# A change to a kernel

A Trainium2 kernel in raw Bass. Each change is traced through the code before it is run; then its result is given, and at the end why.

## The inputs

From the reference program:

~~~python
D_MODEL = 1024
BATCH = 1
SEQ = 256
DEPTH = 2
GRID_W = 64
CTX_LEN = 256
ROPE_THETA = 10000.0
NORM_EPS = 1e-6
SUBLN_EPS = 1e-5
LN_EPS = 1e-5
Q_BLOCK = 128
A_GROUPS = 8
A_WIDTH = D_MODEL // 2
A_GROUP_DIM = A_WIDTH // A_GROUPS
A_CHUNK = 128
B_HEADS = 4
B_HEAD_DIM = 64
B_V_DIM = 2 * B_HEAD_DIM
B_WIDTH = B_HEADS * B_V_DIM
B_QK = B_HEADS * 2 * B_HEAD_DIM
EVEN_IN = 3 * A_WIDTH + 2 * B_QK + 2 * B_WIDTH
EVEN_MIX = A_WIDTH + B_WIDTH
EVEN_SPLITS = (A_WIDTH, 2 * A_WIDTH, 3 * A_WIDTH, 3 * A_WIDTH + B_QK,
               3 * A_WIDTH + 2 * B_QK, 3 * A_WIDTH + 2 * B_QK + B_WIDTH)
C_HEADS = 8
C_NOPE = 128
C_ROPE = 64
C_V = 128
C_Q_RANK = 256
C_KV_RANK = 128
C_WIDTH = C_HEADS * C_V
ODD_IN = C_Q_RANK + C_KV_RANK + C_ROPE + C_WIDTH
ODD_SPLITS = (C_Q_RANK, C_Q_RANK + C_KV_RANK, C_Q_RANK + C_KV_RANK + C_ROPE)
N_EVEN = (DEPTH + 1) // 2
N_ODD = DEPTH // 2
F32 = jnp.float32
GLA_HEADS = 4
GLA_VW = D_MODEL // 2
GLA_DV = GLA_VW // GLA_HEADS
GLA_LORA = 16
def setup_inputs(seed=0):
    out = dict(first_inputs(seed))
    for name, value in second_inputs(seed + 1).items():
        if name != "x":
            out[name + "_2"] = value
    return out
def setup_inputs(seed=0):
    import zlib
    import numpy as np
    out = dict(_drawn_inputs(seed))
    spreads = {}
    factors = {'norm_w': 4.775,
     'ada_b': 3.534,
     'a_bs': 7.172,
     'a_ln_w': 7.886,
     'a_ln_b': 8.0,
     'b_lq1': 4.838,
     'b_lk1': 2.781,
     'b_lq2': 200.0,
     'b_lk2': 4.395,
     'b_subln_w': 6.906,
     'c_q_norm_w': 8.0,
     'c_kv_norm_w': 8.0,
     'gla_a_b_2': 4.827,
     'gla_norm_g_2': 4.761,
     'rwkv_w2_2': 8.0,
     'rwkv_a0_2': 3.099,
     'rwkv_k_k_2': 3.323,
     'rwkv_lnx_g_2': 2.803,
     'rwkv_lnx_b_2': 4.949}
    for name, (base, spread) in spreads.items():
        noise = np.random.default_rng([zlib.crc32(name.encode()), seed]).standard_normal(out[name].shape)
        drawn = base * np.exp(spread * noise) if base else spread * noise
        out[name] = __import__('jax').numpy.asarray(drawn.astype(out[name].dtype))
    for name, factor in factors.items():
        out[name] = (out[name] * factor).astype(out[name].dtype)
    return out
~~~

## The kernel

This version passes the check below. Parts that the changes do not touch are left out, as marked.

~~~python
import math
from contextlib import ExitStack, contextmanager
import numpy as np
import concourse.bass as bass
from concourse import mybir
F32 = mybir.dt.float32
F32R = mybir.dt.float32r
BF16 = mybir.dt.bfloat16
U32 = mybir.dt.uint32
ALU = mybir.AluOpType
ACT = mybir.ActivationFunctionType
AX_X = mybir.AxisListType.X
P = 128
D = 1024
KC = D // P
T = 256
TC = 512
SLOT = 2048
SLOTS = 4
WB = SLOT // KC
PARTS = 4
PART = SLOT // PARTS
BANK = 512
BANKS = 8
A_W, A_G = 512, 8
B_H, B_D, B_V = 4, 64, 128
C_H, C_N, C_R, C_V, C_Q, C_KV = 8, 128, 64, 128, 256, 128
G_H, G_K, G_V, G_LORA, G_TAU = 4, 64, 128, 16, 16.0
# ... lines 29 to 49 left out
def constants():
    i = np.arange(P)
    tiles = lambda a: np.concatenate([a[:P], a[P:]], -1)
    parts = {
        "ident": np.eye(P),
        "ones": np.ones((P, P)),
        "headones": (i[:, None] // 64 == i[None, :] // 64) * 1.0,
# ... lines 57 to 62 stand in the diff
    parts["axcos"], parts["axsin"] = tiles(ca), tiles(sa)
    c, s = rope_tables(S_D)
    parts["cosA"], parts["sinA"] = tiles(c), tiles(s)
    c, s = rope_tables(I_D)
    parts["cosI"], parts["sinI"] = tiles(c), tiles(s)
# ... lines 68 to 71 left out
    at, off = {}, 0
    for name, a in parts.items():
        at[name] = (off, a.shape[1])
        off += a.shape[1]
    return np.concatenate(list(parts.values()), 1).astype(np.float32), at
def masks():
# ... lines 78 to 80 left out
    parts = {"before": chunk & (a < b), "upto": chunk & (a <= b)}
# ... lines 82 to 87 left out
    at, off = {}, 0
    for name, x in parts.items():
        at[name] = (off, x.shape[1])
        off += x.shape[1]
    return np.concatenate(list(parts.values()), 1).astype(np.uint32), at
CONST, CONST_AT = constants()
# ... lines 94 to 104 left out
ROW_AT, _o = {}, 0
for _n, _w in ROWS:
    ROW_AT[_n] = (_o, _w)
    _o += _w
NROWS = _o
class Steps:
    def __init__(self, sem):
        self.sem, self.n = sem, 0
    def step(self, ins):
        ins.then_inc(self.sem, 1)
        self.n += 1
        return self.n
    def settle(self, eng, n=None):
        eng.wait_ge(self.sem, self.n if n is None else n)
def spread(ap, axis, n):
    a = ap.unsqueeze(axis)
    shape = list(a.shape)
    shape[axis] = n
    return a.broadcast_to(shape)
class Core:
    def __init__(self, nc, ctx, dram):
# ... lines 126 to 128 left out
        self.ident = self.sb("ident", [P, P])
        self.cols = self.sb("cols", [P, COLS2])
        self.ring = [self.sb(f"ring{s}", [P, SLOT]) for s in range(SLOTS)]
        self.bank = [ctx.enter_context(nc.psum_tensor(f"bank{b}", [P, BANK], F32)) for b in range(BANKS)]
        self.landed = [self.sem(f"weights_landed{s}") for s in range(SLOTS)]
        self.filled = self.sem("bank_filled")
        self.drained = {"act": self.sem("act_drained"), "dve": self.sem("dve_drained")}
        self.nfilled = 0
        self.hi = [self.sb(f"w_hi{i}", [P, PART], F32R) for i in range(PARTS)]
        self.lo = [self.sb(f"w_lo{i}", [P, PART], F32R) for i in range(PARTS)]
        self.hi_ready, self.lo_ready, self.consumed = self.sem("w_hi_ready"), self.sem("w_lo_ready"), self.sem("w_consumed")
        self.nparts = 0
        self.split_ahead = 0
        self.ndrained = {"act": 0, "dve": 0}
# ... lines 143 to 148 left out
        self.free_at = []
        self.fed = 0
        self.taken = 0
    def sb(self, name, shape, dt=F32):
        self.made[name] = self.made.get(name, 0) + 1
        if self.made[name] > 1:
            name = f"{name}_{self.made[name]}"
        return self.ctx.enter_context(self.nc.sbuf_tensor(name, shape, dt))
# ... lines 157 to 162 left out
    def sem(self, name):
        return self.whole.enter_context(self.nc.semaphore(name))
    def col(self, name, i=0, n=1):
        o = COL_AT[name][0] + i
        return self.cols[:, o:o + n] if o < COLS2 else self.cols1[:, o - COLS2:o - COLS2 + n]
    def feed(self, sync, count):
        end = min(len(self.plan), self.taken_before + count + SLOTS)
        while self.fed < end:
            b = self.fed
            if b >= SLOTS:
                sync.wait_ge(*self.free_at[b - SLOTS])
            src, n = self.plan[b]
# ... lines 175 to 177 left out
            sync.dma_start(dst, src).then_inc(self.landed[b % SLOTS], 16)
            self.fed += 1
    def ask_root(self, dve, x, scale, eps, src=None):
        dve.tensor_scalar(x, x if src is None else src, scale, eps, ALU.mult, ALU.add).then_inc(self.radicand, 1)
# ... lines 182 to 191 left out
    def take(self, pe):
        b = self.taken
        pe.wait_ge(self.landed[b % SLOTS], 16 * (b // SLOTS + 1))
# ... lines 195 to 198 left out
class Fills:
    def __init__(self, k, owners):
        self.k, self.owners = k, owners
        self.base = k.nfilled
        self.dbase = dict(k.ndrained)
        seen = dict(self.dbase)
        self.count = []
        for o in owners:
            seen[o] += 1
            self.count.append((o, seen[o]))
        k.ndrained.update(seen)
    def bank(self, n):
        return self.k.bank[n % BANKS]
    def wait_free(self, pe, n):
        if n >= BANKS:
            owner, count = self.count[n - BANKS]
            pe.wait_ge(self.k.drained[owner], count)
    def wait_drained(self, eng, n):
        owner, count = self.count[n]
        eng.wait_ge(self.k.drained[owner], count)
    def fill(self, ins):
        ins.then_inc(self.k.filled, 1)
        self.k.nfilled += 1
    def wait_full(self, eng, n):
        eng.wait_ge(self.k.filled, self.base + n + 1)
# ... lines 224 to 246 stand in the diff
        act.wait_ge(k.landed[b % SLOTS], 16 * (b // SLOTS + 1))
        if g >= PARTS:
            act.wait_ge(k.consumed, g - PARTS + 1)
        act.activation(k.hi[g % PARTS][:, 0:n], src, ACT.Copy).then_inc(k.hi_ready, 1)
    def low(self, eng, h):
# ... lines 252 to 254 left out
        src, n = self.source(h)
        eng.wait_ge(k.hi_ready, g + 1)
        eng.tensor_tensor(k.lo[g % PARTS][:, 0:n], src, k.hi[g % PARTS][:, 0:n].bitcast(F32), ALU.subtract).then_inc(k.lo_ready, 1)
    def parts(self, pe, h):
        k, g, w = self.k, self.h0 + h, self.widths[h // PARTS]
        pe.wait_ge(k.hi_ready, g + 1)
        pe.wait_ge(k.lo_ready, g + 1)
# ... lines 262 to 265 left out
    def wait_done(self, eng, h):
        eng.wait_ge(self.k.consumed, self.h0 + h + 1)
class Ahead:
    def __init__(self, k):
        self.split = Split(k, [k.plan[k.taken][1] // KC], ahead=True)
        k.split_ahead = PARTS
    def high(self, act):
        for h in range(PARTS):
            self.split.high(act, h)
# ... lines 275 to 287 stand in the diff
                seen[owner(b, i)] += 1
            counts.append(dict(seen))
        k.ndrained.update(seen)
        if beside:
            beside.begin(counts, loaded, 16 * len(loads))
        @block.tensor
        def _(pe):
            if norm:
                norm.tensor(pe)
            for b in range(n):
# ... lines 298 to 303 stand in the diff
                    w = split.parts(pe, PARTS * b + part)
                    if norm and b == 0:
                        norm.wait_chunk(pe, KC // PARTS * (part + 1) - 1)
                    for i, (kind, arg) in enumerate(outs(b)):
# ... lines 308 to 322 left out
        def program(name, eng):
            act, low = name == "act", name == low_on
            if norm and act:
                norm.squares(eng)
            for b in range(-1, n):
                for h in range(PARTS * (b + 1), PARTS * (b + 2)):
                    if h < PARTS * n and act:
                        split.high(eng, h)
                    if h < PARTS * n and low:
                        split.low(eng, h)
                if norm and b == -1 and name != "pool":
                    (norm.scalar if act else norm.vector)(eng)
                if b >= 0 and name != "pool":
                    for i in range(len(outs(b))):
# ... lines 337 to 342 stand in the diff
        def _(act):
            program("act", act)
        @block.vector
# ... lines 346 to 348 left out
        def _(pool):
            program("pool", pool)
        @block.sync
# ... lines 352 to 358 stand in the diff
    if kind == "act":
        return eng.activation(dst, src, func)
    return eng.tensor_copy(dst, src)
def plan_columns(k, w, c0, c1):
    for c in range(c0, c1, WB):
        n = min(WB, c1 - c)
        k.plan.append((w.rearrange("(k p) n -> p k n", p=P)[:, :, c:c + n], KC * n))
def setup(k):
    nc, d = k.nc, k.d
    k.h = k.sb("residual", [P, KC, TC])
    k.ones = k.sb("ones", [P, P])
    k.cols1 = k.sb("cols1", [P, NCOLS - COLS2])
    loaded = k.sem("setup_loaded")
    with nc.Block() as block:
# ... lines 373 to 379 left out
        def _(act):
            o = CONST_AT["ident"][0]
            act.dma_start(k.ident[:, :], d["const"][:, o:o + P]).then_inc(loaded, 16)
            o = CONST_AT["ones"][0]
            act.dma_start(k.ones[:, :], d["const"][:, o:o + P]).then_inc(loaded, 16)
# ... lines 385 to 398 stand in the diff
            @block.scalar
            def _(act):
                k.act.step(act.activation(cond[:, :, :].rearrange("p k c -> p (k c)"), k.col("cond", 0, 16), ACT.Silu))
                k.act.settle(act)
                act.activation(parts[:, :, 0:2], cond[:, :, :], ACT.Copy).then_inc(ready, 1)
                for h in range(PARTS * n):
# ... lines 405 to 411 stand in the diff
                pe.wait_ge(ready, 2)
                for b in range(n):
                    if 2 <= b < KC + 2:
                        rms.sum(pe, b - 2)
                    if b >= MOD_BANKS:
                        pe.wait_ge(k.drained["dve"], k.ndrained["dve"] + b - MOD_BANKS + 1)
                    for part in range(PARTS):
                        hi, lo = split.parts(pe, PARTS * b + part)
                        for c in range(KC // PARTS):
                            cc = KC // PARTS * part + c
                            pe.matmul(k.bank[b % MOD_BANKS][0:4, 0:WB], parts[:, cc, :], hi[:, c, :], start=(cc == 0), stop=False,
                                      skip_group_check=True)
# ... lines 424 to 438 stand in the diff
                    if b < n:
                        for part in range(PARTS):
# ... lines 441 to 465 stand in the diff
        self.squared, self.summed, self.scaled, self.rounded, self.ready = (
            k.sem(f"{s}_{layer}") for s in ("squared", "summed", "scaled", "rounded", "normed"))
        self.rstd = rstd[:, 0:tokens]
    def square(self, act, c):
        act.activation(self.work[:, c, 0:self.tokens], self.k.h[:, c, 0:self.tokens], ACT.Square).then_inc(self.squared, 1)
    def sum(self, pe, c):
        pe.wait_ge(self.squared, c + 1)
        mm = pe.matmul(self.k.bank[7][:, 0:self.tokens], self.k.ones[:, :], self.work[:, c, 0:self.tokens], start=(c == 0), stop=(c == KC - 1))
        if c == KC - 1:
            mm.then_inc(self.summed, 1)
    def stats(self, dve):
        k = self.k
        dve.wait_ge(self.summed, 1)
        k.ask_root(dve, self.rstd, 1.0 / D, 1e-6, k.bank[7][:, 0:self.tokens])
# ... lines 480 to 486 stand in the diff
            k.root(act, self.rstd)
        done = []
        for c in range(KC + 1):
            if c < KC:
# ... lines 491 to 494 left out
                else:
                    for s in range(self.tokens // T):
                        o = self.work[:, c, s * T:s * T + T]
                        k.act.step(act.activation(o, o, ACT.Identity, bias=k.mod[:, self.layer, c, s:s + 1],
                                                  scale=k.mod[:, self.layer, 8 + c, s:s + 1]))
                done.append(k.act.n)
            if c >= 1:
                k.act.settle(act, done[c - 1])
                act.activation(self.out[0][:, c - 1, 0:self.tokens], self.work[:, c - 1, 0:self.tokens], ACT.Copy).then_inc(self.rounded, 1)
    def vector(self, dve):
        k, n = self.k, self.tokens
# ... lines 506 to 511 stand in the diff
            if c >= 2:
                dve.wait_ge(self.rounded, c - 1)
                dve.tensor_tensor(lo[:, c - 2, 0:n], self.work[:, c - 2, 0:n], hi[:, c - 2, 0:n].bitcast(F32), ALU.subtract).then_inc(self.ready, 1)
    def wait_chunk(self, pe, c):
        pe.wait_ge(self.ready, c + 1)
def alone(k, norm):
    with k.nc.Block() as block:
        k.begin()
        ahead = Ahead(k)
# ... lines 521 to 537 left out
class EarlySquares:
    def __init__(self, k, rms, name):
        self.k, self.rms = k, rms
        n = rms.tokens
        self.sq, self.acc = k.sb(f"sq_{name}", [P, 2, n]), k.sb(f"sq_acc_{name}", [P, n])
        self.squared, self.added = k.sem(f"chunks_squared_{name}"), k.sem(f"squares_added_{name}")
    def begin(self, counts, loaded, n_loaded):
        self.steps = self.k.dve.n
        self.drained = [c["dve"] for c in counts]
    def tensor(self, pe, b):
        if b < KC // 2:
            return
        k, bank = self.k, self.k.bank[7][:, 0:self.rms.tokens]
        pe.wait_ge(self.added, KC - 3)
        pe.matmul(bank, k.ones[:, :], self.acc[:, :], start=True, stop=False)
        for j in range(2):
            pe.wait_ge(self.squared, KC - 1 + j)
            mm = pe.matmul(bank, k.ones[:, :], self.sq[:, j, :], start=False, stop=j == 1)
        mm.then_inc(self.rms.summed, 1)
    def scalar(self, act, b):
        k, n = self.k, self.rms.tokens
        act.wait_ge(k.dve.sem, self.steps + n // T * (b + 1))
        act.wait_ge(k.drained["dve"], self.drained[b])
        if b:
            act.wait_ge(self.added, 2 * b - 1)
        for j in range(2):
            act.activation(self.sq[:, j, :], k.h[:, 2 * b + j, 0:n], ACT.Square).then_inc(self.squared, 1)
    def vector(self, dve, b):
        if b == KC // 2 - 1:
            return
        dve.wait_ge(self.squared, 2 * b + 2)
        if b == 0:
            dve.tensor_tensor(self.acc[:, :], self.sq[:, 0, :], self.sq[:, 1, :], ALU.add).then_inc(self.added, 1)
        else:
            for j in range(2):
                dve.wait_ge(self.added, 2 * b - 1 + j)
                dve.tensor_tensor(self.acc[:, :], self.acc[:, :], self.sq[:, j, :], ALU.add).then_inc(self.added, 1)
    def gpsimd(self, pool, b):
        pass
class Totals:
    def __init__(self, k, name):
        self.k = k
        self.acc = k.small_f32[:, KC * T:(KC + 2) * T].rearrange("p (c t) -> p c t", c=2)
        self.summed, self.added = k.sem(f"ln_totals_{name}"), k.sem(f"pairs_added_{name}")
    def begin(self, counts, loaded, n_loaded):
        self.counts = counts
    def tensor(self, pe, b):
        if b < KC // 2:
            return
        k = self.k
        pe.wait_ge(self.added, 2)
        for j in range(2):
            pe.matmul(k.bank[6][:, 0:T], k.ones[:, :], self.acc[:, j, :], start=j == 0, stop=False)
        pe.wait_ge(k.drained["dve"], self.counts[b - 1]["dve"])
        for j in range(2):
            mm = pe.matmul(k.bank[6][:, 0:T], k.ones[:, :], k.y[:, KC - 2 + j, :], start=False, stop=j == 1)
        mm.then_inc(self.summed, 1)
    def scalar(self, act, b):
        pass
    def vector(self, dve, b):
        k, y = self.k, self.k.y
        if b < KC // 2 - 1:
            at = slice(2 * b + 2, 2 * b + 4)
            k.dve.step(dve.tensor_tensor(y[:, at, :], k.xh[:, at, :].bitcast(F32), k.xl[:, at, :].bitcast(F32), ALU.add))
        if b in (1, 2):
            dve.wait_ge(k.drained["dve"], self.counts[b]["dve"])
            if b == 2:
                dve.wait_ge(self.added, 1)
            dve.tensor_tensor(self.acc, y[:, 0:2, :] if b == 1 else self.acc, y[:, 2 * b:2 * b + 2, :], ALU.add).then_inc(self.added, 1)
    def gpsimd(self, pool, b):
        pass
def project_out(k, src, tokens, update, name, beside):
    per = 2 if tokens == T else 1
    outs = [("feature", [(0, P), (P, 2 * P)])] if per == 2 else [("feature", [(0, P)]), ("feature", [(P, 2 * P)])]
    project(k, src, tokens, [WB] * (D // WB), lambda b: outs,
            lambda kind, eng, b, i, bank: update(eng, 2 * b + i, bank), lambda b, i: "dve", beside=beside)
def to_feature_major(k, jobs, name, project_next=False):
# ... lines 615 to 617 left out
    with nc.Block() as block:
        k.begin()
        ahead = Ahead(k) if project_next else None
        fills = Fills(k, ["dve" if pairs else ("act", "dve")[n % 2] for n in range(len(jobs))])
        def views(n):
            dst = jobs[n][1][0] if pairs else jobs[n][1]
            src = fills.bank(n)[0:dst.shape[0], 0:len(jobs[n][0]) * P]
# ... lines 625 to 634 left out
        def _(act):
            if ahead:
                ahead.high(act)
            for n in range(0, len(jobs), 1 if pairs else 2):
                fills.wait_full(act, n)
                if pairs:
                    act.activation(jobs[n][1][0], views(n), ACT.Copy).then_inc(highs, 1)
                else:
                    fills.drain(n, act.activation(jobs[n][1], views(n), ACT.Copy))
        @block.vector
        def _(dve):
            for n in range(0 if pairs else 1, len(jobs), 1 if pairs else 2):
                fills.wait_full(dve, n)
                if pairs:
                    dve.wait_ge(highs, n + 1)
                    fills.drain(n, dve.tensor_tensor(jobs[n][1][1], views(n), jobs[n][1][0].bitcast(F32), ALU.subtract))
# ... lines 651 to 659 left out
def rope_axial(eng, k, x, cos, sin, heads, tmp, S=None):
    S = S or k.pool
# ... lines 662 to 666 left out
    for s in range(2):
        for e in range(2):
            S.step(eng.tensor_tensor(t4[:, :, s, e, :], x4[:, :, s, 1 - e, :], spread(s4[:, s, e, :], 1, heads), ALU.mult))
    S.settle(eng)
    x3, t3 = x.rearrange("p (h d) -> p h d", h=heads), tmp.rearrange("p (h d) -> p h d", h=heads)
# ... lines 672 to 684 stand in the diff
        self.rms = rms
        self.k, self.proj, self.wsT, self.row, self.const, self.mix, self.lam = k, proj, wsT, row, const, mix, lam
        self.tmp = mix[:, 0, A_W:2 * A_W]
        self.vn = mix[:, 1:3, A_W:2 * A_W]
        self.lprod = mix[:, 3, A_W:A_W + 2 * B_D]
        self.stats = k.sb("stats", [P, 4, 6])
        self.mean = k.sb("mean", [P, 4, 2])
        self.rstd = k.sb("rstd", [P, 4])
        self.lsum = k.sb("lsum", [P, 2])
        self.normed, self.mixed, self.gated, self.lams = (k.sem(n) for n in ("v_normed", "v_mixed", "gated", "lambda_sums"))
    def begin(self, counts, loaded, n_loaded):
        self.counts, self.loaded, self.n_loaded = counts, loaded, n_loaded
# ... lines 697 to 710 left out
    def scalar(self, act, b):
        if b == 4:
            act.wait_ge(self.lams, 1)
            act.activation(self.lsum[:, :], self.lsum[:, :], ACT.Exp).then_inc(self.lams, 1)
            self.k.root(act, self.rstd[:, :])
    def gpsimd(self, pool, b):
        if b < 10:
            return
        k = self.k
        m, c0 = (b - 10) // 2, (3 * A_W, 4 * A_W)[b % 2]
        pool.wait_ge(self.loaded, self.n_loaded)
        pool.wait_ge(k.drained["dve"], self.counts[9]["dve"])
        cos, sin = self.const("axcos")[:, m * B_D:m * B_D + B_D], self.const("axsin")[:, m * B_D:m * B_D + B_D]
        rope_axial(pool, k, self.proj[:, m, c0:c0 + 512], cos, sin, 2 * B_H, self.tmp)
        k.pool.settle(pool)
    def norm(self, dve, m):
        S, x = self.k.dve, self.vn[:, m % 2, :]
# ... lines 728 to 733 left out
        dve.tensor_tensor(x, x, self.row("a_ln_b"), ALU.add).then_inc(self.normed, 1)
    def gate(self, dve, m):
        S, out = self.k.dve, self.mix[:, m, 0:A_W]
# ... lines 737 to 748 left out
    def vector(self, dve, b):
        k, S = self.k, self.k.dve
        if b == 4:
            dve.wait_ge(self.loaded, self.n_loaded)
            dve.wait_ge(self.rms.ready, KC)
# ... lines 754 to 756 left out
            dve.wait_ge(k.drained["act"], self.counts[3]["act"])
# ... lines 758 to 781 left out
def diff_attention(k, proj, qT, kT, row, nlam, mix):
# ... lines 783 to 794 left out
    combined, turned, turned_out = k.sem("combined"), k.sem("turned"), k.sem("turned_out")
    mixed, squared, finished = k.sem("attended"), k.sem("out_squared"), k.sem("finished")
    keys = lambda m: (0, TC) if m < 2 else (T, TC)
    with nc.Block() as block:
# ... lines 799 to 839 left out
        def _(act):
            for u in range(n_units + 4):
                if u < n_units:
# ... lines 843 to 846 left out
                    for j in range(2):
                        act.activation(prob[:, u % 3, j, 0:b - a], k.bank[4 * (u % 2) + j][:, 0:b - a], ACT.Exp,
                                       bias=mx[:, u % 3, j:j + 1], scale=B_D ** -0.5,
# ... lines 850 to 913 left out
def attention(k, units, n_keys, scores_of, value_of, scale, bias_of, store, name):
# ... lines 915 to 922 left out
    normed, turned, turned_out = k.sem(f"normed_{name}"), k.sem(f"turned_{name}"), k.sem(f"turned_out_{name}")
    mixed, stored = k.sem(f"attended_{name}"), k.sem(f"stored_{name}")
    bank = lambda u: k.bank[(0, 1, 6, 7)[u % 4]][:, 0:n_keys]
    with nc.Block() as block:
        k.begin()
        ahead = Ahead(k)
# ... lines 929 to 971 left out
        def _(dve):
            S = k.dve
            for u in range(N + 4):
                if u < N:
# ... lines 976 to 979 left out
                    if bias_of is not None:
# ... lines 981 to 985 left out
                        src = prob[:, u % 3, :]
# ... lines 987 to 1006 left out
def odd_project(k, xn, cq, ckv, zT, norm):
    def outs(b):
# ... lines 1009 to 1011 left out
    def store(name, eng, b, i, bank):
# ... lines 1013 to 1055 left out
def odd_queries(k, cqT, ckvT, qnT, qr, knT, v):
    nc = k.nc
    with nc.Block() as block:
# ... lines 1059 to 1105 left out
        def _(act):
            for n in range(0, len(jobs), 2):
                dst, src = piece(n)
                fills.wait_full(act, n)
                fills.drain(n, act.activation(dst, src, ACT.Copy))
        @block.vector
        def _(dve):
            for n in range(1, len(jobs), 2):
                dst, src = piece(n)
                fills.wait_full(dve, n)
                fills.drain(n, dve.tensor_copy(dst, src))
# ... lines 1117 to 1136 left out
def load(k, name, pairs):
    nc = k.nc
    loaded = k.sem(f"loaded_{name}")
    with nc.Block() as block:
# ... lines 1141 to 1145 left out
        def _(act):
            for dst, src in pairs:
                act.dma_start(dst, src).then_inc(loaded, 16)
            act.wait_ge(loaded, 16 * len(pairs))
def first_block(k):
    nc, d = k.nc, k.d
    h = k.h
    def residual(layer):
        def update(dve, n, bank):
            for s in range(2):
                c, o, which = (n, h[:, n, s * T:s * T + T], s) if layer == 0 else (n + s, h[:, n + s, 0:T], 0)
                ins = dve.scalar_tensor_tensor(out=o, in0=bank[:, s * T:s * T + T], scalar=k.mod[:, layer, 16 + c, which:which + 1],
                                               in1=o, op0=ALU.mult, op1=ALU.add)
                if s == 0:
                    k.dve.step(ins)
# ... lines 1161 to 1176 stand in the diff
            modulation(k, rms)
            with k.room():
                proj = k.sb("proj", [P, 4, 7 * A_W])
# ... lines 1180 to 1186 stand in the diff
                for c0, dst in ((3 * A_W, qT), (4 * A_W, kT)):
                    for m in range(4):
                        jobs.append(([proj[:, m, c0 + P * f:c0 + P * f + P] for f in range(4)], dst[:, :, m * P:m * P + P]))
                to_feature_major(k, jobs, "even_qk")
# ... lines 1191 to 1196 left out
            rms = RmsNorm(k, 1, TC, rstd, "sums")
            project_out(k, mixT, TC, residual(0), "even", EarlySquares(k, rms, "even"))
        with k.room():
# ... lines 1200 to 1202 left out
            with k.room():
                xn = k.sb("xn1_hi", [P, KC, TC], F32R), k.sb("xn1_lo", [P, KC, TC], F32R)
# ... lines 1205 to 1230 left out
            def store(dve, unit, bank):
# ... lines 1232 to 1243 left out
            rms = RmsNorm(k, None, T, rstd, "sums", (k.xh, k.xl))
# ... lines 1245 to 1249 left out
class LayerNorm:
    def __init__(self, k, g, b, name, work, totalled):
        self.k, self.g, self.b, self.totalled = k, g, b, totalled
        self.y = k.y
        self.work, self.mean, self.rstd = work[:, 0:KC, :], work[:, KC, :], work[:, KC + 1, :]
        if not k.norms:
            k.ln_sems = [k.sem(s) for s in ("ln_summed", "ln_centred", "ln_squared", "ln_scaled", "ln_rounded", "ln_ready")]
        self.summed, self.centred, self.squared, self.scaled, self.rounded, self.ready = k.ln_sems
        self.before, self.chunks = k.norms, KC * k.norms
        k.norms += 1
    def tensor(self, pe):
        k = self.k
        for c in range(KC):
            pe.wait_ge(self.squared, self.chunks + c + 1)
            mm = pe.matmul(k.bank[7][:, 0:T], k.ones[:, :], self.work[:, c, :], start=(c == 0), stop=(c == KC - 1))
        mm.then_inc(self.summed, 1)
# ... lines 1266 to 1289 left out
        k, S = self.k, self.k.dve
# ... lines 1291 to 1315 left out
def recurrent_project(k, b, loads, beside):
    whole = [("feature", [(0, P), (P, 2 * P)])]
    kinds = {"lora": [("feature", [(64, 160), (0, 64)])], "gal": [("feature", [(0, G_LORA)])], "raw": whole, "gq": whole, "gk": whole,
             "gv": [("token", 0), ("token", 1)], "gg": [("token", 0), ("token", 1)]}
    def store(kind, eng, blk, i, bank):
        name = RECURRENT[blk][0]
        both = bank[:, :].rearrange("p (a t) -> p a t", a=2)
# ... lines 1323 to 1332 left out
    project(k, (k.xh, k.xl), T, [n for _, n in RECURRENT], lambda blk: kinds[RECURRENT[blk][0]], store,
            lambda blk, i: "dve" if blk < 2 else "act", loads=loads, beside=beside)
class Preparation:
    def __init__(self, k, b, const):
        self.k, self.b, self.const = k, b, const
        self.shifted, self.lora, self.low, self.gates, self.logs, self.scans, self.cums, self.exps, self.norm_sq, self.norm_sum = (
            k.sem(n) for n in ("lora_shifted", "lora_ready", "low_rank_done", "gates_ready", "gla_logs", "gla_scans", "decay_sums",
                               "exps", "kk_squared", "kk_summed"))
    def begin(self, counts, loaded, n_loaded):
        self.counts, self.loaded, self.n_loaded = counts, loaded, n_loaded
# ... lines 1343 to 1405 left out
    def gpsimd(self, pool, blk):
        pass
    def shift(self, dve, c0, c1):
        k, S, x, d = self.k, self.k.dve, self.b["raw"], self.b["shift"]
# ... lines 1410 to 1417 left out
        k, b, S, const = self.k, self.b, self.k.dve, self.const
# ... lines 1419 to 1497 left out
            S.step(dve.scalar_tensor_tensor(out=A(b["at"]), in0=A(kk), scalar=-1.0, in1=A(b["la"]), op0=ALU.mult, op1=ALU.mult))
# ... lines 1499 to 1511 left out
    kinds = [("XT", "bt", "at", "joinT1", 8), ("LT", "bt", "at", "before", 8), ("X", "at", "bt", "join1", 8),
             ("MakT", "kt", "at", "before", 8), ("MrbT", "bt", "rt", "upto", 8), ("MrkT", "kt", "rt", "upto", 8),
             ("AT", "gki", "gqi", "upto", 4)]
# ... lines 1515 to 1559 left out
    for _ in levels:
# ... lines 1561 to 1613 left out
    outs, outs_out = k.sem("chunk_outputs"), k.sem("chunk_outputs_drained")
    rows = lambda h: slice(64 * (h % 2), 64 * (h % 2) + 64)
# ... lines 1616 to 1701 left out
                S.step(dve.tensor_tensor(b["S"][:, :, :], b["S"][:, :, :], spread(b["gdec"][:, :, last], 2, P), ALU.mult))
                S.settle(dve)
                dve.wait_ge(s3, 2 * c + 1)
                dve.tensor_tensor(b["S"][:, :, :], b["S"][:, :, :], k.bank[5][:, 0:2 * P].rearrange("p (f e) -> p f e", f=2),
                                  ALU.add).then_inc(s3_out, 1)
# ... lines 1707 to 1777 left out
        y, xh, xl = k.y[:, n:n + 2, :], k.xh[:, n:n + 2, :].bitcast(F32), k.xl[:, n:n + 2, :].bitcast(F32)
# ... lines 1779 to 1799 left out
        const = lambda name: cpart[:, P + 2:P + 2 + T]
# ... lines 1801 to 1804 left out
        mix = k.sb("mix2", [P, 2, D])
# ... lines 1806 to 1891 left out
    def __init__(self, k, b, const, norm, work):
        self.k, self.b, self.const, self.norm = k, b, const, norm
        flat = work.rearrange("p c t -> p (c t)")
        self.relu = flat[:, 0:6 * T].rearrange("p (n m t) -> p n m t", n=3, m=2)
        self.tmp, self.tmp_pool = flat[:, 6 * T:8 * T], flat[:, 8 * T:10 * T]
        self.best = k.sb("best8", [P, 2, 8])
        self.rotated, self.turned, self.turned_out, self.scored, self.rectified, self.used, self.q_pool, self.q_dve, self.q_turned = (
            k.sem(n) for n in ("index_rotated", "index_turned", "index_turned_out", "index_scored", "rectified", "relu_used",
                               "q_rotated_pool", "q_rotated_dve", "q_turned"))
    def begin(self, counts, loaded, n_loaded):
        self.counts, self.loaded, self.n_loaded = counts, loaded, n_loaded
    def bank(self, n):
        return self.k.bank[(2, 6, 7, 3)[n % 4]]
# ... lines 1905 to 1949 left out
        src = bank[:, 0:cols]
# ... lines 1951 to 1977 left out
    def gpsimd(self, pool, blk):
        if blk != 6:
            return
        b, const = self.b, self.const
        pool.wait_ge(self.loaded, self.n_loaded)
        pool.wait_ge(self.norm.ready, self.norm.chunks + KC)
        pool.wait_ge(self.k.drained["act"], self.counts[4]["act"])
        rotate_halves(pool, self.k.pool, b["q"][:, :, 0:WB], 2, const("cosA"), const("sinA"), self.tmp_pool, self.q_pool)
# ... lines 1986 to 1998 left out
        S, const, best = self.k.dve, self.const, self.best
        score, bias = self.b["score"], self.b["bias"]
# ... lines 2001 to 2005 left out
        for _ in range(TOPK // 8):
# ... lines 2007 to 2019 left out
        k, b, const, S = self.k, self.b, self.const, self.k.dve
# ... lines 2021 to 2090 left out
STEPS = ROUND * PAIR
POOL_ROUNDS = 5
HALF_J = P_N // 2
GROUP = 4
# ... lines 2095 to 2104 left out
class Peer:
    def __init__(self, k, layer, hidden, qT, keys, iota):
        self.k, self.layer, self.hidden, self.qT, self.keys = k, layer, hidden, qT, keys
# ... lines 2108 to 2125 left out
        at = 0
# ... lines 2127 to 2151 left out
        self.b0, self.h0 = k.taken, k.nparts
# ... lines 2153 to 2158 left out
        slot = (self.b0 + s) % SLOTS
# ... lines 2160 to 2165 left out
        slot = (self.b0 + s) % SLOTS
# ... lines 2167 to 2316 left out
        k, S = self.k, self.k.dve
# ... lines 2318 to 2366 left out
        S, gate = self.k.dve, self.gate
# ... lines 2368 to 2374 left out
        k, S = self.k, self.k.dve
# ... lines 2376 to 2389 left out
        at = bass.ds(r * (STEPS * GROUP) + n * GROUP, GROUP)
# ... lines 2391 to 2428 left out
    def vector(self, dve):
# ... lines 2430 to 2468 left out
        for q in range(KC // 2):
            at = slice(2 * q, 2 * q + 2)
# ... lines 2471 to 2473 left out
        for q in range(KC // 2):
            at = slice(2 * q, 2 * q + 2)
            dve.scalar_tensor_tensor(out=y[:, at, :], in0=y[:, at, :], scalar=DN_ALPHA,
                                     in1=k.bank[q][:, :].rearrange("p (c t) -> p c t", c=2), op0=ALU.mult, op1=ALU.add).then_inc(self.updated, 1)
    def gpsimd(self, pool):
        with pool.Fori(0, POOL_ROUNDS) as r:
            for s in range(ROUND):
                for q in range(PARTS):
                    self.low(pool, r, s, q)
        pool.wait_ge(self.applied, 2 * HALF_J)
        pool.memset(self.k.ones, 1.0).then_inc(self.ones_ready, 1)
    def load_slot(self, sync, side, r, s, j):
        k = self.k
        slot = (self.b0 + s) % SLOTS
# ... lines 2488 to 2506 left out
        norm = LayerNorm(k, ("mix_g", 8 * layer), ("mix_b", 8 * layer), f"mix{layer}", view(HALF_J, KC + 2), totalled)
# ... lines 2508 to 2533 left out
    for c0, c1 in recurrent_columns():
# ... lines 2535 to 2538 left out
    for c0, c1 in ((kw, end), (qi, kw), (kv, qi), (q, kv)):
# ... lines 2540 to 2542 left out
def second_block(k, out):
# ... lines 2544 to 2547 left out
    k.ones = k.small_f32[:, SMALL // 2 - P:SMALL // 2]
# ... lines 2549 to 2552 left out
    norm = LayerNorm(k, ("ffn_g", 8), ("ffn_b", 8), "ffn1", k.sb("ln_work", [P, KC + 2, T]), totalled)
    stored = k.sem("out_stored")
    with nc.Block() as block:
# ... lines 2556 to 2567 left out
        def _(sync):
            for c in range(0, KC, 2):
                sync.wait_ge(norm.rounded, norm.chunks + c + 2)
                sync.dma_start(out.rearrange("(k p) t -> p k t", p=P)[:, c:c + 2, :], norm.work[:, c:c + 2, :]).then_inc(stored, 16)
# ... lines 2572 to 2580 stand in the diff
    plan_columns(k, d["odd_w_in"], C_Q + C_KV + C_R, C_Q + C_KV + C_R + D)
    for g in range(2):
        k.plan.append((d["c_wq_b"].rearrange("(k p) n -> p k n", p=P)[:, :, 768 * g:768 * g + 768], 2 * 768))
    k.plan.append((d["c_wkv_b"], SLOT))
# ... lines 2585 to 2591 left out
        k.xh, k.xl = k.sb("x_hi", [P, KC, T], F32R), k.sb("x_lo", [P, KC, T], F32R)
# ... lines 2593 to 2637 left out
~~~

## The check

Each version is built for the chip and then run in the instruction-level simulator with its race detector on. The run must end, and the outputs must be finite and agree with the reference within bounds. A version can fail by a data race, a semaphore race, a deadlock, NaN or inf, wrong values, a read of memory that it has not written, or a refusal by the build. The simulator fills memory that was never written with NaN and refuses most reads of bytes that still belong to an earlier tile.

## Change 1, to the kernel above

~~~diff
--- before.py
+++ after.py
@@ -57,6 +57,7 @@
         "iota": np.tile(i, (P, 1)) * 1.0,
         "iota16": np.tile(np.arange(16), (P, 1)) * 1.0,
         "headsel": (i[:, None] // 64 == np.arange(2)[None, :]) * 1.0,
+        "modsel": ((i[:, None] % 32 // 4 == np.arange(16)[None, :] // 2) & (i[:, None] % 2 == np.arange(16)[None, :] % 2)) * 1.0,
         "within": np.tile((np.arange(T) % CH != 0) * 1.0, (P, 1)),
     }
     ca, sa = axial_tables()
@@ -224,23 +225,30 @@
     def drain(self, n, ins):
         ins.then_inc(self.k.drained[self.owners[n]], 1)
 class Split:
-    def __init__(self, k, widths, ahead=False):
+    def __init__(self, k, widths, ahead=False, between=None):
         self.k, self.widths = k, widths
-        self.b0, self.h0 = k.taken, k.nparts
+        self.h0 = k.nparts
+        self.slots = [k.taken + b for b in range(len(widths))]
         self.done_before = 0
         if ahead:
             return
-        k.taken += len(widths)
         k.nparts += PARTS * len(widths)
-        k.free_at += [(k.lo_ready, self.h0 + PARTS * (b + 1)) for b in range(len(widths))]
+        freed = [(k.lo_ready, self.h0 + PARTS * (b + 1)) for b in range(len(widths))]
+        if between:
+            self.slots = [k.taken + b for b in between.blocks]
+            between.slots = [k.taken + b for b in between.own]
+            order = sorted(zip(between.blocks + between.own, freed + between.freed()))
+            freed = [at for _, at in order]
+        k.taken += len(freed)
+        k.free_at += freed
         self.done_before = k.split_ahead
         k.split_ahead = 0
     def source(self, h):
-        b = self.b0 + h // PARTS
+        b = self.slots[h // PARTS]
         n = self.widths[h // PARTS] * KC // PARTS
         return self.k.ring[b % SLOTS][:, (h % PARTS) * n:(h % PARTS) * n + n], n
     def high(self, act, h):
-        k, b, g = self.k, self.b0 + h // PARTS, self.h0 + h
+        k, b, g = self.k, self.slots[h // PARTS], self.h0 + h
         if h < self.done_before:
             return
         src, n = self.source(h)
@@ -275,13 +283,13 @@
     def low(self, pool):
         for h in range(PARTS):
             self.split.low(pool, h)
-def project(k, x, tokens, widths, outs, store, owner, low_on="pool", norm=None, loads=(), beside=None):
+def project(k, x, tokens, widths, outs, store, owner, low_on="pool", norm=None, loads=(), beside=None, between=None):
     nc = k.nc
     n = len(widths)
     loaded = k.sem(f"loaded{k.taken}") if loads else None
     with nc.Block() as block:
         k.begin()
-        split = Split(k, widths)
+        split = Split(k, widths, between=between)
         counts, seen = [], dict(k.ndrained)
         for b in range(n):
             for i in range(len(outs(b))):
@@ -298,6 +306,8 @@
                 if b >= 2:
                     for name in ("act", "dve"):
                         pe.wait_ge(k.drained[name], counts[b - 2][name])
+                if between:
+                    between.tensor(pe, b)
                 if beside:
                     beside.tensor(pe, b)
                 for part in range(PARTS):
@@ -337,6 +347,8 @@
                         if owner(b, i) == name:
                             split.wait_done(eng, PARTS * b + PARTS - 1)
                             store(name, eng, b, i, k.bank[4 * (b % 2) + i]).then_inc(k.drained[name], 1)
+                if between and b >= 0:
+                    {"act": between.scalar, "dve": between.vector, "pool": between.gpsimd}[name](eng, b)
                 if beside and b >= 0:
                     {"act": beside.scalar, "dve": beside.vector, "pool": beside.gpsimd}[name](eng, b)
         @block.scalar
@@ -352,7 +364,7 @@
         def _(sync):
             for dst, src in loads:
                 sync.dma_start(dst, src).then_inc(loaded, 16)
-            k.feed(sync, n)
+            k.feed(sync, n + (len(between.own) if between else 0))
             if loads:
                 sync.wait_ge(loaded, 16 * len(loads))
 def copy(kind, eng, dst, src, func=ACT.Copy):
@@ -385,14 +397,18 @@
             act.dma_start(k.h[:, :, 0:T], d["xT"].rearrange("(k p) t -> p k t", p=P)).then_inc(loaded, 16)
             act.dma_start(k.h[:, :, T:TC], d["ctxT"].rearrange("(k p) t -> p k t", p=P)).then_inc(loaded, 16)
             act.wait_ge(loaded, 96)
+def weigh_scale(k, dve, layer):
+    scale = k.mod[:, layer, 8:16, :]
+    k.dve.step(dve.scalar_tensor_tensor(out=scale, in0=scale, scalar=1.0, in1=spread(k.col("norm_w", 8 * layer, 8), 2, 2),
+                                        op0=ALU.add, op1=ALU.mult))
 def modulation(k, rms):
     nc = k.nc
-    n = 24
+    n = 12
+    parts = k.padded[:, :, 28:32]
     with k.room():
         cond = k.sb("silu_cond", [P, KC, 2])
-        parts = k.sb("cond_parts", [P, KC, 4], F32R)
         rowed = k.sb("mod_rows", [4, n, WB])
-        ready, turned = k.sem("cond_ready"), k.sem("mod_turned")
+        ready, turned = k.sem("cond_ready"), k.mod_turned
         with nc.Block() as block:
             k.begin()
             split = Split(k, [WB] * n)
@@ -405,7 +421,7 @@
                     split.high(act, h)
                     if h % PARTS == PARTS - 1 and 1 <= h // PARTS <= KC:
                         rms.square(act, h // PARTS - 1)
-                    if h == PARTS * (KC + 4) - 1:
+                    if h == PARTS * (KC + 3) - 1:
                         k.root(act, rms.rstd)
             @block.tensor
             def _(pe):
@@ -424,15 +440,16 @@
                             mm = pe.matmul(k.bank[b % MOD_BANKS][0:2, 0:WB], parts[:, cc, 0:2], lo[:, c, :], start=False,
                                            stop=(cc == KC - 1), skip_group_check=True)
                         split.done(mm)
-                for layer in range(2):
-                    pe.wait_ge(k.drained["dve"], k.ndrained["dve"] + 12 * (layer + 1))
-                    for f in range(24):
-                        mm = pe.transpose(k.bank[layer][:, 4 * f:4 * f + 4], rowed[:, 12 * layer + f // 2, (f % 2) * P:(f % 2) * P + P],
-                                          k.ident[0:4, 0:4])
-                    mm.then_inc(turned, 1)
+                pe.wait_ge(k.drained["dve"], k.ndrained["dve"] + n)
+                for f in range(24):
+                    mm = pe.transpose(k.bank[0][:, 4 * f:4 * f + 4], rowed[:, f // 2, (f % 2) * P:(f % 2) * P + P], k.ident[0:4, 0:4])
+                mm.then_inc(turned, 1)
             @block.vector
             def _(dve):
                 S = k.dve
+                for c0 in (0, PADDED // 2 + 2):
+                    S.step(dve.tensor_scalar(k.padded[:, :, c0:c0 + 28], spread(k.ones[:, 0:28], 1, KC), 0.0, None, ALU.mult))
+                S.settle(dve)
                 dve.wait_ge(ready, 1)
                 dve.tensor_tensor(parts[:, :, 2:4], cond[:, :, :], parts[:, :, 0:2].bitcast(F32), ALU.subtract).then_inc(ready, 1)
                 for b in range(n + 1):
@@ -441,25 +458,76 @@
                             split.low(dve, PARTS * b + part)
                     if b >= 1:
                         split.wait_done(dve, PARTS * b - 1)
-                        if b == KC + 3:
+                        if b == KC + 2:
                             rms.stats(dve)
                         dve.tensor_copy(rowed[:, b - 1, :], k.bank[(b - 1) % MOD_BANKS][0:4, 0:WB]).then_inc(k.drained["dve"], 1)
-                for layer in range(2):
-                    dve.wait_ge(turned, layer + 1)
-                    bank = k.bank[layer][:, 0:96].rearrange("p (f q c) -> p f q c", q=2, c=2)
-                    mod = k.mod[:, layer, :, :]
-                    S.step(dve.tensor_tensor(mod, bank[:, :, 0, :], spread(k.col("ada_b", 24 * layer, 24), 2, 2), ALU.add))
-                    S.settle(dve)
-                    S.step(dve.tensor_tensor(mod, mod, bank[:, :, 1, :], ALU.add))
-                    S.settle(dve)
-                    scale = k.mod[:, layer, 8:16, :]
-                    S.step(dve.scalar_tensor_tensor(out=scale, in0=scale, scalar=1.0, in1=spread(k.col("norm_w", 8 * layer, 8), 2, 2),
-                                                    op0=ALU.add, op1=ALU.mult))
+                dve.wait_ge(turned, 1)
+                bank = k.bank[0][:, 0:96].rearrange("p (f q c) -> p f q c", q=2, c=2)
+                mod = k.mod[:, 0, :, :]
+                S.step(dve.tensor_tensor(mod, bank[:, :, 0, :], spread(k.col("ada_b", 0, 24), 2, 2), ALU.add))
+                S.settle(dve)
+                S.step(dve.tensor_tensor(mod, mod, bank[:, :, 1, :], ALU.add))
+                S.settle(dve)
+                weigh_scale(k, dve, 0)
             @block.sync
             def _(sync):
                 k.feed(sync, n)
         k.ndrained["dve"] += n
 MOD_BANKS = BANKS - 1
+PADDED = 60
+class Deferred:
+    COUNT = 12
+    def __init__(self, k):
+        self.k = k
+        self.blocks = [0, 1] + [2 * b - 1 for b in range(2, self.COUNT + 2)]
+        self.own = [2 * j + 2 for j in range(self.COUNT)]
+        self.hi, self.lo = k.xh, k.xl
+        self.high, self.low, self.summed, self.kept = (k.sem(n) for n in ("ada_high", "ada_low", "ada_summed", "ada_kept"))
+    def freed(self):
+        return [(self.low, j + 1) for j in range(self.COUNT)]
+    def source(self, j):
+        return self.k.ring[self.slots[j] % SLOTS][:, :].rearrange("p (k n) -> p k n", k=KC)
+    def bank(self, j):
+        return self.k.bank[4 * (j % 2) + 3][0:32, WB:2 * WB]
+    def tensor(self, pe, b):
+        j = b - 2
+        if not 0 <= j < self.COUNT:
+            return
+        k = self.k
+        pe.wait_ge(self.low, j + 1)
+        if j >= 2:
+            pe.wait_ge(self.kept, j - 1)
+        at = 28 - 4 * (j % 8)
+        for c in range(KC):
+            for q, w in enumerate((self.hi, self.lo)):
+                mm = pe.matmul(self.bank(j), k.padded[:, c, at:at + 32], w[:, c, :], start=c == 0 and q == 0, stop=c == KC - 1 and q == 1)
+        mm.then_inc(self.summed, 1)
+    def scalar(self, act, b):
+        if b >= self.COUNT:
+            return
+        k, slot = self.k, self.slots[b]
+        act.wait_ge(k.landed[slot % SLOTS], 16 * (slot // SLOTS + 1))
+        if b:
+            act.wait_ge(self.summed, b)
+        act.activation(self.hi[:, :, :], self.source(b), ACT.Copy).then_inc(self.high, 1)
+    def vector(self, dve, b):
+        j = b - 2
+        if 0 <= j < self.COUNT:
+            dve.wait_ge(self.summed, j + 1)
+            rows = self.k.mod_rows[0:32, j // 8, :]
+            if j % 8 == 0:
+                dve.tensor_copy(rows, self.bank(j)).then_inc(self.kept, 1)
+            else:
+                dve.wait_ge(self.kept, j)
+                dve.tensor_tensor(rows, rows, self.bank(j), ALU.add).then_inc(self.kept, 1)
+        if b >= self.COUNT:
+            return
+        dve.wait_ge(self.high, b + 1)
+        if b:
+            dve.wait_ge(self.summed, b)
+        dve.tensor_tensor(self.lo[:, :, :], self.source(b), self.hi[:, :, :].bitcast(F32), ALU.subtract).then_inc(self.low, 1)
+    def gpsimd(self, pool, b):
+        pass
 class RmsNorm:
     def __init__(self, k, layer, tokens, rstd, early, out=None, work=None):
         self.k, self.layer, self.tokens, self.out, self.work, self.early = k, layer, tokens, out, work, early
@@ -480,7 +548,27 @@
     def squares(self, act):
         pass
     def tensor(self, pe):
-        pass
+        if self.layer != 1:
+            return
+        k = self.k
+        for s in range(2):
+            for q in range(2):
+                mm = pe.matmul(k.bank[4][:, 16 * (2 * s + q):16 * (2 * s + q) + 16], k.mod_rows[0:32, s, q * P:q * P + P], k.modsel[0:32, :],
+                               start=True, stop=True)
+        mm.then_inc(k.mod_turned, 1)
+    def modulate(self, dve):
+        k, S = self.k, self.k.dve
+        mod = k.mod[:, 1, :, :]
+        dve.wait_ge(k.mod_turned, 2)
+        bias = spread(k.col("ada_b", 24, 24), 2, 2)
+        for s, n in ((0, 16), (1, 8)):
+            by_half = lambda x: x.rearrange("p (j q) c -> p j q c", q=2)
+            src = k.bank[4][:, 32 * s:32 * s + 32].rearrange("p (q j c) -> p j q c", q=2, c=2)[:, 0:n // 2, :, :]
+            f = slice(16 * s, 16 * s + n)
+            S.step(dve.tensor_tensor(by_half(mod[:, f, :]), src, by_half(bias[:, f, :]), ALU.add))
+        S.settle(dve)
+        weigh_scale(k, dve, 1)
+        S.settle(dve)
     def scalar(self, act):
         k = self.k
         if self.early == "sums":
@@ -506,6 +594,8 @@
         hi, lo = self.out
         if self.early == "sums":
             self.stats(dve)
+        if self.layer == 1:
+            self.modulate(dve)
         for c in range(KC + 2):
             if c < KC:
                 dve.tensor_tensor(self.work[:, c, 0:n], k.h[:, c, 0:n], self.rstd, ALU.mult).then_inc(self.scaled, 1)
@@ -672,13 +762,13 @@
     S.step(eng.tensor_tensor(x3, x3, spread(cos, 1, heads), ALU.mult))
     S.settle(eng)
     S.step(eng.tensor_tensor(x3, x3, t3, ALU.add))
-def even_project(k, xn, proj, norm, beside, loads):
+def even_project(k, xn, proj, norm, beside, loads, between):
     kinds = ["gelu"] * 4 + ["silu"] * 2 + ["copy"] * 6 + ["silu"] * 2
     def store(name, eng, b, i, bank):
         func = {"gelu": ACT.Gelu, "silu": ACT.Silu, "copy": ACT.Copy}[kinds[b]]
         return copy(name, eng, proj[:, i, b * WB:b * WB + WB], bank[:, 0:WB], func)
     project(k, xn, TC, [WB] * 14, lambda b: [("token", m) for m in range(TC // P)], store,
-            lambda b, i: "dve" if kinds[b] == "copy" else "act", norm=norm, beside=beside, loads=loads)
+            lambda b, i: "dve" if kinds[b] == "copy" else "act", norm=norm, beside=beside, loads=loads, between=between)
 SPATIAL_AT = 7
 class SpatialGating:
     def __init__(self, k, proj, wsT, row, const, mix, lam, rms):
@@ -1161,16 +1251,21 @@
             return ins
         return update
     with k.room():
-        rows = k.sb("rows", [P, NROWS])
+        rows = k.sb("rows", [P, ROW_AT["gla_g"][0]])
         consts = k.sb("consts", [P, 2 * 128])
         wsT = k.sb("wsT", [P, A_G, P])
         row = lambda name, n=None: rows[:, ROW_AT[name][0]:ROW_AT[name][0] + (n or ROW_AT[name][1])]
         const = lambda name: consts[:, 0:128] if name == "axcos" else consts[:, 128:256]
         o = CONST_AT["axcos"][0]
-        loads = [(rows[:, :], d["rows"].partition_broadcast(P)), (consts[:, :], d["const"][:, o:o + 256]), (wsT[:, :, :], d["a_wsT"])]
+        loads = [(rows[:, :], d["rows"][0:ROW_AT["gla_g"][0]].partition_broadcast(P)), (consts[:, :], d["const"][:, o:o + 256]), (wsT[:, :, :], d["a_wsT"])]
         nlam = k.sb("nlam", [P, 16])[:, 0:1]
         rstd = k.sb("rms_rstd", [P, TC])
         k.mod = k.sb("mod", [P, 2, 24, 2])
+        k.mod_rows = k.sb("mod_rows1", [P, 2, WB])
+        k.mod_turned = k.sem("mod_turned")
+        k.padded = k.sb("cond_parts", [P, KC, PADDED], F32R)
+        k.modsel = k.sb("modsel", [P, 16])
+        loads.append((k.modsel[:, :], d["const"][:, CONST_AT["modsel"][0]:CONST_AT["modsel"][0] + 16]))
         with k.room():
             mix = k.sb("mix", [P, 4, D])
             rms = RmsNorm(k, 0, TC, rstd, "stats", work=mix.rearrange("p m n -> p (m n)").rearrange("p (c t) -> p c t", c=KC))
@@ -1180,7 +1275,7 @@
                 with k.room():
                     xn = k.sb("xn_hi", [P, KC, TC], F32R), k.sb("xn_lo", [P, KC, TC], F32R)
                     rms.out = xn
-                    even_project(k, xn, proj, rms, SpatialGating(k, proj, wsT, row, const, mix, nlam, rms), loads)
+                    even_project(k, xn, proj, rms, SpatialGating(k, proj, wsT, row, const, mix, nlam, rms), loads, Deferred(k))
                 qT = k.sb("qT", [P, B_H, TC])
                 kT = k.sb("kT", [P, B_H, TC])
                 jobs = []
@@ -2572,9 +2667,12 @@
             sync.wait_ge(stored, 16 * (KC // 2))
 def plan_weights(k):
     d = k.d
-    for layer in range(2):
-        plan_columns(k, d["ada_w"][layer], 0, 3 * D)
-    plan_columns(k, d["even_w_in"], 0, 7 * A_W)
+    plan_columns(k, d["ada_w"][0], 0, 3 * D)
+    plan_columns(k, d["even_w_in"], 0, WB)
+    for b in range(1, 14):
+        plan_columns(k, d["even_w_in"], WB * b, WB * b + WB)
+        if b <= Deferred.COUNT:
+            plan_columns(k, d["ada_w"][1], WB * b - WB, WB * b)
     plan_columns(k, d["even_w_out"], 0, D)
     plan_columns(k, d["odd_w_in"], 0, C_Q)
     plan_columns(k, d["odd_w_in"], C_Q, C_Q + C_KV + C_R)
~~~

### Trace

1. Hunks in order.
- `constants`: new `"modsel"` [128,16].
- `Split`: `between`, `self.slots`, merged `k.free_at`.
- `project`: `between` hooks ahead of `beside`, `feed` count raised.
- `modulation`: n 24 to 12, `parts` is `k.padded[:, :, 28:32]`, root at KC+3, one transpose group into bank 0, zeroing of `k.padded`, layer 0 only.
- `Deferred`: semaphores `ada_*`, `k.xh`/`k.xl`, ring slots, banks 3 and 7 columns 256:512, `mod_rows`.
- `RmsNorm.tensor`/`modulate`: bank 4, `mod_turned`, layer 1 of `k.mod`.
- `even_project`, `first_block`: shorter `rows`, new buffers, a fourth load.
- `plan_weights`: interleaved plan.

2. Plan order. After 12 ada blocks (3072/256), the plan is E0, E1, A0, E2, A1, ..., E12, A11, E13. E_b sits at 2b-1 for b>=1: E1 at 1, E2 at 3, E13 at 25. `self.blocks = [0, 1] + [2*b-1 for b in 2..13]` gives 3..25, 14 entries. `own = [2j+2]` gives 2..24. Total 26 = 14+12. The match closes.

3. `freed` order. `sorted(zip(between.blocks + between.own, freed + between.freed()))` has unique first keys, so semaphore objects are never compared. `k.free_at` thus follows plan order, with A_j freed at `(self.low, j+1)`. That `low` increment follows the subtract, which waits `self.high` j+1, so both ring readers are done. E blocks are freed by `lo_ready`, as before.

4. Could `feed` deadlock? Position p is loaded when p-4 is freed. Act's program at outer b does high for E(b+1), stores b, then high of A_b. A_0 (position 2) needs no free. E2 (3) neither. A1 (4) needs E0 freed. E3 (5) needs E1 freed. A2 (6) needs A0 low, E4 (7) needs E2. Act at b=2 splits E3, stores E2, then A2. A0's low happens on DVE at its b=0 after `high` 1. In general E(b+1) at 2b+1 needs position 2b-3 = E(b-1), freed at pool iteration b-2; A_b at 2b+2 needs A(b-2), low at DVE iteration b-2. All precede. The last: E13 at 25 needs 21 = E11. Closed.

5. Deferred on PE. At b=2: `pe.wait_ge(self.low, 1)`, DVE trip 0. DVE trip 0 waits `high` 1, act trip 0 after act's stores of block 0. Both depend only on PE block 0. At PE b: needs low b-1, from DVE trip b-2, which needs `summed` b-2, signalled at PE b-1. Act trip b waits `summed` b, signalled at PE b+1, before E(b+1) matmuls. Act trip b=1: `summed` 1 is signalled at PE b=2 start, which needs the drains of block 0 only and low 1. Act trip 1 comes after it stores block 1, whose `wait_done` is consumed. PE at 2 needs no hi of E2 yet, but act has split E2 before anyway. DVE trip 2: `summed` 1, kept, then `high` 3, which needs `summed` 2 at PE b=3, which needs low 2 and drains of block 1. Fine.

6. Does the beside order tangle with this? `pe` waits `counts[b-2]`, then `between.tensor`, then `beside.tensor`. At DVE trip b, `between.vector` waits `high` b+1 and `summed` b, the latter from PE b+1, whose `between.tensor` precedes `beside.tensor(b+1)`. `SpatialGating.scalar` at 4 waits `lams` 1, from DVE's beside at trip 4; DVE gets there after `between.vector(4)`, needing `high` 5, which act issues before its beside at 4. No cycle. SpatialGating's tensor body is left out; its PE part at b can depend on DVE trips before b, and DVE trip b-1 needs `summed` b-1, PE b. That is signalled ahead of the beside call at the same b, so the wait is satisfiable.

7. Final count: j = 0..11 for b = 2..13. DVE adds j=11 at b=13. `kept` reaches 12. `summed` for j=11 is at PE b=13, present. `summed` at act b=11 is 11, from PE b=12. Good.

8. WAR on `hi`/`lo`: act's rewrite of `hi` waits `summed` b, meaning matmuls of A(b-1) done; DVE's read of `hi` for A(b-1) finished before `low` b, which PE waited on. `summed` follows `low`, so the ordering is transitive. DVE's rewrite of `lo` waits `summed` b as well.

9. Banks. `bank(j)` is bank 3 (even j) or 7 (odd j), partitions 0-31, columns 256:512. Project stores use `k.bank[4*(b%2)+i]`, columns 0:256 for i=0..3. At PE b=2, j=0 goes to bank 3; E2's group m=3 also goes to bank 3. Before writing, PE waited for block 0's drains, so nobody reads bank 3 columns 0:256. Then the A0 group completes (start to stop) before E2 matmuls on bank 3 begin. E2's start in bank 3 clears bits, not data, so A0's sums at 256:512 stay. But DVE reads bank 3 columns 256:512 at its trip b=2, after `split.wait_done` for E2 and `summed` 1. The `wait_done` lies within `if owner(b, i) == name`; for gelu blocks owner is act, so DVE does not wait, and DVE can read bank 3 while PE writes E2 into bank 3, quadrant 0. Is it a collision?

10. Follow step 9. `Deferred.vector(dve, 2)` does only `dve.wait_ge(self.summed, 1)` and then `dve.tensor_copy(rows, self.bank(0))`. PE signals `summed` and goes straight into `beside.tensor` and E2's `split.parts` matmuls, with m=3 writing bank 3 columns 0:256, all partitions. Nothing orders those against the copy. The Trainium skill's PSUM page says two engines on one bank × quadrant at once collide, even on disjoint columns, and that `first_mm` touches the whole bank's bits. DVE at trip 2: it finished trip 1, including `high` 2 and `summed` 1, then goes on to low of A1. Trip 2 starts about when A1's low completes, while PE is possibly in E2. E2's matmuls wait for hi/lo parts already split. PE runs E2 for 4 parts, four token blocks each; the copy may well fall in it. Likewise Act draining bank 3 columns 0:256 for block 2 (owner act) may coincide with DVE reading columns 256:512.

11. Is there precedent for such sharing in the printed code? In `outs` of one feature pair, both regions of a bank are read by one engine after done. `Totals` and `EarlySquares` use banks 6 and 7, where project with at most two outs uses 0,1,4,5, so these are separate banks. The printed unchanged lines thus keep `Totals` and `EarlySquares` apart from the project's banks. Whether the detector keys on bank or on bytes is not shown; the check names "a PSUM bank conflict". The byte ranges themselves are disjoint and ordered: reuse of bank(j) at j+2 waits `kept` j-1, value j-1 meaning job j-2 read.

12. Other accesses briefly. `modulate` reads bank 4, columns 0:64. PE `RmsNorm.tensor` writes it as norm at the start of layer 1's project; block 1 later uses bank 4+i, only after norm's `wait_chunk` on part 0, b=0, which follows `ready`, which follows `modulate`'s `settle`. Earlier readers of bank 4 lie in previous blocks. `mod_rows` were written in an earlier block. `start=True, stop=True` four times in one bank: bits only are cleared, so data stays.

13. Selection. A_j: `at = 28-4*(j%8)`, with parts at 28:32, so output rows 4(j%8)..+3 are conditioned and others are zero. Rows order: hi0, hi1, lo0, lo1; `modsel` picks p//4 == col//2 and p%2 == col%2, summing hi and lo. For s=1 only rows 0..15 hold data; others are zeros by the padded matmul. Feature f = 2j+q matches `"p (j q) c"`. Zeroed columns: 0:28 and 32:60, so every lane is written before use. fp32 matmul of `mod_rows`, both operands F32; legal.

14. `act` scale for layer 1 reads `k.mod` after `scaled`, incremented after `modulate`. `k.ones` is read by the DVE in `modulation` after `setup` ended. `k.xh`/`k.xl`: `Deferred` needs them made before, and `k.sb("x_hi")` stands in an elided context; [P,8,256] fits 256-wide weights. `k.modsel` is loaded within the even project and used after it. `rows` shortened to `gla_g`; the order in ROWS is left out. The root at `KC+3` matches `stats` at DVE b=KC+2, and the last sum at PE b=KC+1=9 is inside n=12; act's high for block 10 ends at 43 = 4·11-1, no cycle because DVE's b=10 needs only block 9.

15. Weighing: semaphore counts, slots, values and liveness close. What stands is the bank sharing of step 10: DVE's `self.bank(j)` read in bank 3 or 7 beside PE's unordered start and writes for token group m=3 in the same bank and quadrant, repeated for j = 0..11. It would be met at b=2, ahead of any comparison of values. The forecast is a data race by bank conflict, with some doubt because the bytes are disjoint.

Verdict before the run: it fails with a data race (chance of passing: 36 in 100).

### Result

The version failed with a data race.

~~~text
PsumBankConflict: PSUM bank conflict (core 0): DVE READ(bank3) and the earlier PE WRITE(bank3) both use PSUM bank 3, partitions 0-31, and nothing orders them: the earlier instruction is PE instruction #456 and engine DVE is only synchronized with PE instructions through #432.
Prior Instruction I-1009 :  PE Matmult out=[dt.float32@bank3_set:[[512, 128], [1, 256]]] in=[dt.float32r@w_lo0_set+256:[[512, 128], [1, 256]], dt.float32r@xn_hi_set+896:[[4096, 128], [1, 128]]] start_tensor_calc=False stop_tensor_calc=False tile_size=(128, 128) tile_position=(0, 0)  update:S[w_consumed]++1
Current Instruction I-2840 : DVE TensorCopy wait:S[ada_summed]>=1 out=[dt.float32@mod_rows1_set:[[512, 32], [1, 256]]] in=[dt.float32@bank3_set+256:[[512, 32], [1, 256]]]  update:S[ada_kept]++1
  F
~~~

## Trying a fix

Steps 9 and 10 found this fault. DVE's TensorCopy I-2840 reads bank3+256 after ada_summed>=1. PE's I-1009, #456, writes token group 3 of block 2 into bank3, while DVE is synchronized with PE only through #432. A repair has to order every such read before the block's matmuls.

~~~diff
--- before.py
+++ after.py
@@ -496,6 +496,4 @@
         k = self.k
         pe.wait_ge(self.low, j + 1)
-        if j >= 2:
-            pe.wait_ge(self.kept, j - 1)
         at = 28 - 4 * (j % 8)
         for c in range(KC):
@@ -503,4 +501,5 @@
                 mm = pe.matmul(self.bank(j), k.padded[:, c, at:at + 32], w[:, c, :], start=c == 0 and q == 0, stop=c == KC - 1 and q == 1)
         mm.then_inc(self.summed, 1)
+        pe.wait_ge(self.kept, j + 1)
     def scalar(self, act, b):
         if b >= self.COUNT:
@@ -512,5 +511,5 @@
         act.activation(self.hi[:, :, :], self.source(b), ACT.Copy).then_inc(self.high, 1)
     def vector(self, dve, b):
-        j = b - 2
+        j = b - 1
         if 0 <= j < self.COUNT:
             dve.wait_ge(self.summed, j + 1)
~~~

PE at block b now waits for kept b - 1 before writing token groups, and DVE copies that job in trip b - 1, where it already waited for summed b - 1. That trip's stores need PE only through block b - 1, so no cycle shows. Block b - 2's drains precede the ada matmuls, which keeps ACT off the bank. Twelve copies remain. The risks are left-out SpatialGating waits or banks, and a later fault in modulate. Chance of passing: 77 in 100.

The patched version passed the check.

The pass confirms that the new order closes the conflict; nothing was run on a chip. It cures the fault: PE now waits out each DVE copy, giving up that overlap. "has to order every such read before the block's matmuls" is too narrow: a read after those matmuls and ACT's drains would also do. "already waited for `summed` b - 1" fails for job 11: trip 12 waited only for 11. No run tested alone the removal of the older `kept` wait.

## Why change 1 failed

The rule that decides the case stands in the Trainium skill's PSUM page: TensorE writes and VectorE reads in one bank and quadrant must not overlap, disjoint columns included. In the printed lines of this `project` before the change, only token groups used banks 3 and 7; the body of `SpatialGating`'s tensor part is left out. `wait_done` held each store until PE had consumed the block, and PE waited for `counts[b - 2]` before reuse. A chip would be harmed if the two overlap (not run).

The trace in hindsight. The forecast was right. Steps 9 and 10 decided it, naming b=2, bank 3 and the missing order. Step 15's "repeated for j = 0..11" is false: at b=6..11 `kinds` is copy, DVE owns the stores and has already made `wait_done`, so j=4..9 are ordered. Six jobs, 0..3 and 10, 11, are exposed. Step 11's "reuse of bank(j) at j+2 waits `kept` j-1" mixes two indices: job j waits for j-1, meaning job j-2 was read, so the reuse by job j+2 waits for j+1. Its conclusion that the reuse is ordered holds. Step 11 also quotes "a PSUM bank conflict" from the check, which has no such words; it names a data race. Step 14's "DVE's b=10 needs only block 9" is false: that trip first runs `split.low` for block 10, which waits for act's highs of block 10. There is still no cycle, since act issues those highs before `k.root`. The result settles step 11's doubt whether the detector goes by bank or by bytes: by bank. Step 10's second conflict, act's drain beside the DVE read, is absent from the patched version: PE starts the block's matmuls only after `kept`, and act's drains follow them. Step 6 rests in part on left-out `SpatialGating` lines.

To carry over. When new work is put in unused columns of a PSUM bank that another accumulation group also uses, check that each access to it, read or write, is ordered against every other engine's access to that bank and quadrant; a read ordered only after its own producer is not enough.
